# A change to a kernel

A Trainium2 kernel in Tile. Each change is traced through the code before it is run; then its result is given, and at the end why.

## The inputs

From the reference program:

~~~python
D_MODEL = 1024
BATCH = 1
SEQ = 2048
DEPTH = 1
CHUNK = 64
MEM_LEN = 256
FOX_HEADS = 8
FOX_HEAD_DIM = 64
FOX_WIDTH = FOX_HEADS * FOX_HEAD_DIM
POOL_WIDTH = D_MODEL - FOX_WIDTH
POOL_WINDOWS = (2, 4, 8, 16)
POOL_GROUPS = len(POOL_WINDOWS)
POOL_GROUP_DIM = POOL_WIDTH // POOL_GROUPS
IN_COLS = 3 * FOX_WIDTH + POOL_WIDTH + FOX_HEADS
MEM_HEADS = 4
MEM_HEAD_DIM = 128
MEM_WIDTH = MEM_HEADS * MEM_HEAD_DIM
D_FF = ((-(-8 * D_MODEL // 3) + 255) // 256) * 256
Q_BLOCK = 128
EPS = 1e-6
kernel_name = "fox_pool_hybrid_encoder"
_drawn_inputs = setup_inputs
def setup_inputs(seed: int = 0) -> dict:
    key = jax.random.key(seed)
    ks = jax.random.split(key, 24)
    f32 = jnp.float32
    D = D_MODEL
    def nrm(k, shape, fan_in):
        return jax.random.normal(k, shape, f32) * (fan_in ** -0.5)
    def gain(k, shape):
        return 1.0 + 0.05 * jax.random.normal(k, shape, f32)
    return {
        "x": jax.random.normal(ks[0], (BATCH, SEQ, D), f32),
        "mem": jax.random.normal(ks[1], (BATCH, MEM_LEN, D), f32),
        "g_mix": gain(ks[2], (DEPTH, D)),
        "w_in": nrm(ks[3], (DEPTH, D, IN_COLS), D),
        "b_forget": 3.0 + 0.5 * jax.random.normal(ks[4], (DEPTH, FOX_HEADS), f32),
        "g_q_fox": gain(ks[5], (DEPTH, FOX_HEAD_DIM)),
        "g_k_fox": gain(ks[6], (DEPTH, FOX_HEAD_DIM)),
        "w_pool": nrm(ks[7], (DEPTH, POOL_GROUPS, POOL_GROUP_DIM, POOL_GROUP_DIM), POOL_GROUP_DIM),
        "pool_scale": gain(ks[8], (DEPTH, POOL_WIDTH)),
        "w_out": nrm(ks[9], (DEPTH, D, D), D),
        "g_mem_q": gain(ks[10], (DEPTH, D)),
        "g_mem_kv": gain(ks[11], (DEPTH, D)),
        "w_mem_q": nrm(ks[12], (DEPTH, D, MEM_WIDTH), D),
        "w_mem_kv": nrm(ks[13], (DEPTH, D, 2 * MEM_WIDTH), D),
        "g_q_mem": gain(ks[14], (DEPTH, MEM_HEAD_DIM)),
        "g_k_mem": gain(ks[15], (DEPTH, MEM_HEAD_DIM)),
        "w_mem_out": nrm(ks[16], (DEPTH, MEM_WIDTH, D), MEM_WIDTH),
        "g_ffn": gain(ks[17], (DEPTH, D)),
        "w_gate_up": nrm(ks[18], (DEPTH, D, 2 * D_FF), D),
        "w_down": nrm(ks[19], (DEPTH, D_FF, D), D_FF),
    }
def setup_inputs(seed=0):
    import zlib
    import numpy as np
    out = dict(_drawn_inputs(seed))
    spreads = {}
    factors = {'g_q_fox': 6.075,
     'g_k_fox': 5.966,
     'g_mem_q': 8.0,
     'g_mem_kv': 8.0,
     'g_q_mem': 8.0,
     'g_k_mem': 8.0,
     'g_ffn': 8.0}
    for name, (base, spread) in spreads.items():
        noise = np.random.default_rng([zlib.crc32(name.encode()), seed]).standard_normal(out[name].shape)
        drawn = base * np.exp(spread * noise) if base else spread * noise
        out[name] = __import__('jax').numpy.asarray(drawn.astype(out[name].dtype))
    for name, factor in factors.items():
        out[name] = (out[name] * factor).astype(out[name].dtype)
    return out
~~~

## The kernel

This version passes the check below. Parts that the changes do not touch are left out, as marked.

~~~python
from contextlib import ExitStack
import concourse.bass as bass
import concourse.tile as tile
from concourse import mybir
from concourse.masks import make_identity
from concourse._compat import with_exitstack
F32 = mybir.dt.float32
F32R = mybir.dt.float32r
AF = mybir.ActivationFunctionType
ALU = mybir.AluOpType
AX = mybir.AxisListType
PSUM = bass.MemoryType.PSUM
DRAM = bass.MemoryType.DRAM
P = 128
S = 2048
D = 1024
KD = D // P
NT = S // P
H = 8
# ... lines 20 to 22 left out
NG = 4
MEM = 256
MH = 4
MW = MH * P
# ... lines 27 to 29 left out
BIG = 3.0e38
# ... lines 31 to 34 left out
def block_kernel(ctx: ExitStack, tc: tile.TileContext, x, xT, memT, cols, rows, w_qkvf, w_p, w_pool, w_out,
                 w_mem_q, w_mem_kv, w_mem_out, w_gu, w_down, g_ffn_row, out):
    nc = tc.nc
    EN = mybir.EngineType
    in_order = lambda *more: tc.manual_schedule(engines={EN.PE, *more})
    act, dve, pool, pe, sp = nc.scalar, nc.vector, nc.gpsimd, nc.tensor, nc.sync
    def opened(stack, name, bufs=1, **kw):
        return stack.enter_context(tc.tile_pool(name=name, bufs=bufs, reuse_waits="tile", **kw))
    def f(ap):
        return ap.bitcast(F32)
    def turned(out, src):
        return pe.transpose(out.bitcast(F32R), src, identr[:])
    def needs(inst, *others):
        for o in others:
            tc.add_manual_dep(inst.ins, o.ins.name, mybir.DependencyInfo(mybir.DependencyClass.Sync, mybir.DependencyReason.DATA))
    def sub_hi(lo, src, hi, eng=None):
        (eng or dve).tensor_tensor(out=lo, in0=src, in1=f(hi), op=ALU.subtract)
    def mm3(ps, st, mv, first, last, goes_on=False):
        (sh, sl), (mh, ml) = st, mv
        pe.matmul(ps, lhsT=sh, rhs=mh, start=first, stop=False, skip_group_check=goes_on)
        pe.matmul(ps, lhsT=sh, rhs=ml, start=False, stop=False, skip_group_check=goes_on)
        pe.matmul(ps, lhsT=sl, rhs=mh, start=False, stop=last, skip_group_check=goes_on)
    def rsqrt(outp, ms, inv_n=None):
# ... lines 58 to 68 left out
    g_mix, g_mem_q, g_mem_kv = (colt[:, 8 * i:8 * i + 8] for i in range(3))
# ... lines 70 to 74 left out
    ones = cst.tile([P, P], F32, name="ones")
# ... lines 76 to 93 left out
    h1d = [dr.tile([P, D], F32, name=f"h1d{n}") for n in range(NT)]
    h2d = [dr.tile([P, D], F32, name=f"h2d{n}") for n in range(NT)]
# ... lines 96 to 98 left out
    B = 256
# ... lines 100 to 117 left out
    def x_load(b, src=xTk, qs=range(4)):
# ... lines 119 to 126 left out
    def x_split(tiles, part=None, qs=range(4), join=True):
        for q in qs:
# ... lines 129 to 131 left out
            if part is not None:
                sq = xp.tile([P, 2, B], F32, tag="xsq", name="xsq", bufs=2)[:] if q else part
# ... lines 134 to 148 left out
        act.activation(hi, raw, AF.Copy, scale=gain)
        dve.scalar_tensor_tensor(out=lo, in0=raw, scalar=gain, in1=f(hi), op0=ALU.mult, op1=ALU.subtract)
    def split(hi, lo, raw, gain=None, eng=None):
# ... lines 152 to 161 left out
    with ExitStack() as c0:
# ... lines 163 to 172 left out
        def token_rstd(ssp, outp):
            ms = xp.tile([P, 2], F32, tag="ms", name="ms", bufs=2)
# ... lines 175 to 178 left out
        first = in_order(EN.DVE, EN.Activation, EN.Pool, EN.SP)
# ... lines 180 to 189 left out
        def split_kv(k):
            t_ = slab(k % 3, dt=F32R)
# ... lines 192 to 218 left out
        for k in range(KD):
# ... lines 220 to 230 left out
            for m in range(2):
                ms_ = slice(m * P, (m + 1) * P)
                for a in range(2):
                    as_ = slice(a * MW, (a + 1) * MW)
# ... lines 235 to 263 left out
        def mem_key_norms():
            for m in range(2):
                act.activation(msk[m][:], mks[m][:], AF.Square)
                ms = zp.tile([P, MH], F32, tag="mkms", name="mkms", bufs=2)
# ... lines 268 to 272 left out
        def mem_keys():
            for m in range(2):
                tp = tpp.tile([P, MH, P], F32, tag="tp", name="tp", bufs=3)
# ... lines 276 to 281 left out
        with ExitStack() as c1:
# ... lines 283 to 301 left out
            def normed_heads(i, z):
# ... lines 303 to 312 left out
                ms = zp.tile([P, 2 * H], F32, tag="zms", name="zms", bufs=2)
# ... lines 314 to 333 left out
            def to_heads(i, zr, qs):
                for q in qs:
                    st = zp.tile([P, 4, P], F32, tag="st", name="st", bufs=4)
                    tp = tpp.tile([P, 4, P], F32, tag="tp", name="tp", bufs=3)
# ... lines 338 to 487 left out
            project_p(*nxt, zs, range(NPRE, KD))
# ... lines 489 to 491 left out
            first.__exit__(None, None, None)
    cdr = cd[:].rearrange("(h i) t -> h (i t)", h=H)
    def load_values(h):
        v = hp.tile([P, NT, P], F32R, tag="v", name="v", bufs=2)
        sp.dma_start(f(v[:]), vd[h])
        return v
    def load_head(h, pl, queue=sp):
# ... lines 499 to 506 left out
    with xstack:
# ... lines 508 to 513 left out
        def turn_w_pool():
            tp = tpp.tile([P, NG, P], F32, tag="tp", name="tp", bufs=3)
            for g in range(NG):
                pe.transpose(tp[:, g], raw_pool[:, g], ident[:])
            for g in range(NG):
                split_gain(wpT[0][:, g], wpT[1][:, g], tp[:, g], pscale[:, g:g + 1])
        def fold_w_pool():
            for a in range(2):
                for g in range(NG):
                    ps = zpp.tile([P, 512], F32, tag="z", name="fold", bufs=4)
                    hi, lo = wop[g, a]
                    mm3(ps[:], (wpT[0][:, g], wpT[1][:, g]), (hi[:], lo[:]), True, True)
                    split(hi[:], lo[:], ps[:])
        def windows(b, pT):
            cur = pT
            mixed = pt.tile([P, NG, B], F32, tag="mixed", name="mixed")
            for st in range(NG):
# ... lines 531 to 533 left out
                dve.tensor_tensor(out=nx[:, st:, lead:], in0=cur[:, st:, lead:],
                                   in1=cur[:, st:, lead - sh:HIS + B - sh], op=ALU.add)
                dve.scalar_tensor_tensor(out=mixed[:, st], in0=nx[:, st, HIS:], scalar=1.0 / (2 * sh),
                                         in1=pT[:, st, HIS:], op0=ALU.mult, op1=ALU.subtract)
                if b == 0:
                    dve.tensor_tensor(out=mixed[:, st, :HIS], in0=nx[:, st, HIS:2 * HIS], in1=pinv[:, st],
                                      op=ALU.mult)
# ... lines 541 to 544 left out
        def mixed_parts(mixed):
# ... lines 546 to 548 left out
            sub_hi(mxl[:], mixed[:], mxh[:])
            return mxh, mxl
        def out_pool(b, mxh, mxl):
            for j in range(2):
                i = 2 * b + j
                ts = slice(j * P, (j + 1) * P)
                if b < NB - 1:
                    xr = pt.tile([P, D], F32, tag="xr", name="xr", bufs=4)[:]
                    sp.dma_start(xr, x[i * P:(i + 1) * P, :])
                else:
                    xr = x_last[:, j]
                for a in range(2):
                    ps = tpp.tile([P, 512], F32, tag="tp", name="oo", bufs=3)
                    for g in range(NG):
                        mm3(ps[:], (mxh[:, g, ts], mxl[:, g, ts]), (wop[g, a][0][:], wop[g, a][1][:]),
                            g == 0, g == NG - 1)
                    as_ = slice(a * 512, (a + 1) * 512)
                    dve.tensor_tensor(out=xr[:, as_], in0=ps[:], in1=xr[:, as_], op=ALU.add)
                (pool if b < NB - 1 else sp).dma_start(h1d[i][:], xr)
        with in_order():
            mixed, mxs, wop = {}, {}, {}
            for n in range(NB + 2):
                if 0 < n < NB:
                    hs, ls = nxt
                    zs = [zpp.tile([P, 2, B], F32, tag="z", name="zp", bufs=4) for _ in range(2)]
                    project_p(hs, ls, zs, range(KD), range(2))
# ... lines 575 to 579 left out
                    project_p(hs, ls, zs, range(KD), range(2, 4))
# ... lines 581 to 592 left out
                if n == NB:
                    lstack.close()
                    hp = opened(hps, "hp")
                    x_last = hp.tile([P, 2, D], F32, tag="v", name="xr", bufs=2)
                    sp.dma_start(x_last[:], x[(NT - 2) * P:, :].rearrange("(j p) c -> p j c", p=P))
# ... lines 598 to 621 left out
    def load_cat(i):
# ... lines 623 to 625 left out
        sp.dma_start(cats[i][2], catT[i // 4][:, i % 4 * P:(i % 4 + 1) * P].rearrange("(k p) t -> p k t", p=P))
    def split_cat(i):
        hi, lo, raw = cats[i]
        dve.tensor_copy(hi, raw)
        sub_hi(lo, raw, hi)
    with ExitStack() as c0:
        spool = opened(c0, "spool")
        tpool = opened(c0, "tpool")
# ... lines 634 to 637 left out
        def later(n, fn):
            due.append([n, fn])
        def tick():
            for e_ in due:
                e_[0] -= 1
            for e_ in [e_ for e_ in due if e_[0] <= 0]:
                due.remove(e_)
                e_[1]()
        def row_tile(b, g, dt):
            n, w_ = f"s{b}g{g}", min(1024, 512 * (b + 1) - 1024 * g)
            t_ = spool.tile([P, 4 * w_ + 2], dt, tag=n, name=n, bufs=1)
            if dt == F32R:
                dve.memset(f(t_[:, 4 * w_:]), 0.0)
            return t_[:, :4 * w_].rearrange("p (q c) -> p q c", q=4)
        def score_items(unit):
            h, b = unit["u"]
            qs, kh, kl, cb, v = unit["head"]
            unit["l"] = l = tpool.tile([P, 4, 2], F32, tag="l", name="l", bufs=4)
# ... lines 656 to 658 left out
            for q in range(4):
                i = 4 * b + q
                n = (i + 1) * P
                s = [t_[:, q] for t_ in tiles]
# ... lines 663 to 666 left out
                mx = tpool.tile([P, 5], F32, tag="mx", name="mx", bufs=8)
                for c in range(b + 1):
# ... lines 669 to 671 left out
                    ps = sps.tile([P, 512], F32, tag="s", name="sps", bufs=3)
                    for a, kk in enumerate((kh, kl)):
                        pe.matmul(ps[:, :wn], lhsT=qs[:, i * P:(i + 1) * P], rhs=kk[:, 512 * c:512 * c + wn],
                                  start=(a == 0), stop=(a == 1))
                    dve.tensor_tensor_reduce(out=s[c // 2][:, 512 * (c % 2):512 * (c % 2) + w], in0=ps[:, :w], in1=(cm[:, :w] if c == b else cb[:, cs]),
                                             scale=1.0, scalar=BIG, op0=ALU.add, op1=ALU.min, accum_out=mx[:, c:c + 1])
                    if c == b:
                        ng = mx[:, 4:5] if b else mx[:, 0:1]
                        if b:
                            later(3, lambda mx=mx, ng=ng: dve.tensor_reduce(out=ng, in_=mx[:, :b + 1], axis=AX.X,
                                                                             op=ALU.min))
                        def expo(s=s, l=l, q=q, ng=ng, n=n, g=0):
                            v_ = s[g][:, :min(1024, n - 1024 * g)]
                            unit["exps"][g].append(act.activation(v_, v_, AF.Exp, bias=ng, scale=-1.0,
                                                                  accum_out=l[:, q, g:g + 1]))
                        later(EX, expo)
                        if n > 1024:
                            later(EX + X2, lambda expo=expo: expo(g=1))
                    yield True
            later(EX + X2 + INV, lambda: inverse(unit))
        def inverse(unit):
            h, b = unit["u"]
            l = unit["l"]
            li = tpool.tile([P, 4], F32, tag="li", name="li", bufs=8)
            pool.tensor_tensor(out=li[:], in0=l[:, :, 0], in1=l[:, :, 1], op=ALU.add)
            def turned_over():
                dve.reciprocal(li[:], li[:])
                sp.dma_start(ld[4 * h + b], li[:])
                later(BACK - RECIP, lambda: inverse_back(unit))
            later(RECIP, turned_over)
        def inverse_back(unit):
            h, b = unit["u"]
            unit["lb"] = lbs = tpool.tile([P, 512], F32, tag="lbs", name="lbs", bufs=3)
            sp.dma_start(lbs[:], ld[4 * h + b].rearrange("t q -> (t q)").partition_broadcast(P))
        def finish(unit, acc):
            h, b = unit["u"]
            fo = tpool.tile([P, 512], F32, tag="fo", name="fo", bufs=3)
            if h < H - 1:
                act.copy(fo[:], acc[:])
            else:
                act.copy(fo[:DH], acc[DH:])
                dve.tensor_tensor(out=fo[:DH], in0=acc[:DH], in1=fo[:DH], op=ALU.add)
            later(SCALE, lambda: scale(unit, fo))
        def scale(unit, fo):
            h, b = unit["u"]
            rows = P if h < H - 1 else DH
            pool.tensor_tensor(out=fo[:rows].rearrange("p (q t) -> p q t", q=4), in0=fo[:rows].rearrange("p (q t) -> p q t", q=4),
                               in1=unit["lb"][:rows].rearrange("p (t q) -> p q t", q=4), op=ALU.mult)
            cat = catT[b][h * DH:(h + 1) * DH, :]
            (sp if h < H - 1 else pool).dma_start(cat, fo[:DH])
            if h < H - 1:
                later(ADDED, lambda: pool.dma_start(cat, fo[DH:], accum_op=ALU.add))
        nchunk = [0]
        def value_items(unit):
# ... lines 726 to 731 left out
            def weighted(j, qa, ph, pl):
                for pm in (ph, pl):
                    state["n"] += 1
                    pe.matmul(acc[:, qa * P:], lhsT=v[:, j, :], rhs=pm[:, qa * P:], start=state["n"] == 1,
                              stop=state["n"] == 2 * nk)
            def step(flush=False):
                for e_ in list(wait):
                    e_[0] -= 1
                    if e_[0] < 0 or flush:
                        wait.remove(e_)
                        weighted(*e_[1])
            for j in range(nk):
# ... lines 744 to 749 left out
                tp = tps.tile([P, 512], F32, tag="tp", name="tp", bufs=3)
                for q in range(q0, 4):
                    t_ = turned(tp[:, q * P:(q + 1) * P], rows[:, q, j % 8 * P:(j % 8 + 1) * P])
                    if j % 8 == 0:
                        needs(t_, exps[q])
                ph = tpool.tile([P, 512], F32R, tag="ph", name="ph", bufs=5)
                pl = tpool.tile([P, 512], F32R, tag="pl", name="pl", bufs=5)
                if qa < q0:
                    for t_ in (ph, pl):
                        pool.memset(f(t_[:, qa * P:q0 * P]), 0.0)
# ... lines 760 to 762 left out
                if nchunk[0] % SHARE == 0 and 0 < j < nk - 4 and not (h == H - 1 and b >= 2):
                    lag += 2
                    pf = tpool.tile([P, 512], F32, tag="pf", name="pf", bufs=2)
                    act.copy(pf[:], tp[:])
                    pool.tensor_tensor(out=ph[:], in0=pf[:], in1=ones[:, 0:1].to_broadcast([P, 512]), op=ALU.mult)
                    sub_hi(pl[:], pf[:], ph[:], pool)
                else:
                    act.copy(ph[:, sl], tp[:, sl])
                    sub_hi(pl[:, sl], tp[:, sl], ph[:, sl])
# ... lines 772 to 777 left out
            later(2, drain)
        heads = {0: (*head0, v0)}
        units = [dict(u=(h, b)) for h in range(H) for b in range(NT // 4)]
        def halves(pl):
            t_ = [slab(n, pl, F32R) for n in range(4)]
            return [(t_[n // 4][:, n % 4 * 512:(n % 4 + 1) * 512], t_[2 + n // 4][:, n % 4 * 512:(n % 4 + 1) * 512])
                        for n in range(8)]
        def load_w_of():
            for n, (hi, lo) in enumerate(halves(hpa)):
                g, a = n // 2, n % 2
                wof[g, a] = hi, lo
                sp.dma_start(f(lo), wod[g][:, a * 512:(a + 1) * 512])
                later(10 + 4 * n, lambda hi=hi, lo=lo: split(hi, lo, f(lo), eng=pool))
        def load_w_q():
            for n, (hi, lo) in enumerate(halves(hpb)):
                wq[n] = hi, lo
                sp.dma_start(f(lo), wqd[n // 2][n % 2 * P:(n % 2 + 1) * P, :])
                job = lambda hi=hi, lo=lo, n=n: split(hi, lo, f(lo), g_mem_q[:, n:n + 1])
                if n < 4:
                    later(8 + 3 * n, job)
                else:
                    (rest if n < 6 else last_parts).append(job)
        def all_scores():
            for un in units:
                h, b = un["u"]
                if b == 1 and h + 1 < H:
                    heads[h + 1] = load_head(h + 1, (hpa, hpb)[(h + 1) % 2])
                elif b == 1:
                    load_w_of()
                if b == 3 and h + 1 < H:
                    heads[h + 1] += (load_values(h + 1),)
                un["head"] = heads[h]
                yield from score_items(un)
            load_cat(0)
            later(4, lambda: split_cat(0))
# ... lines 813 to 831 left out
                tick()
            for job in rest:
                job()
    def viewed(pl, tag, w, eng):
        v_ = pl.tile([P, w + 16], F32R, tag=tag, name=tag, bufs=1)
        eng.memset(f(v_[:, w:]), 0.0)
        return v_[:, :w]
    def turn(bank, src, n, hi, lo, gain=None, after=None):
        for q in range(0, n, 4):
            tp = bank()
            for e_ in range(4):
                if after is None:
                    pe.transpose(tp[:, e_], src[:, q + e_], ident[:])
                else:
                    needs(turned(tp[:, e_], src[:, q + e_]), after)
            if gain is None:
                act.copy(hi(q), tp[:])
                sub_hi(lo(q), tp[:], hi(q))
            else:
                act.activation(hi(q), tp[:], AF.Copy, scale=gain)
                dve.scalar_tensor_tensor(out=lo(q), in0=tp[:], scalar=gain, in1=f(hi(q)), op0=ALU.mult,
                                         op1=ALU.subtract)
    FT = 512
    hTd = [dr.tile([KD, P, FT], F32, name=f"hTd{n}") for n in range(S // FT)]
    actd = [[dr.tile([P, FT], F32, name=f"act{t}b{n}") for n in range(S // FT)] for t in range(NF)]
    SLABS = ("x11", "x12", "s2", "s1")
    NK = NF // 2
    wsum = [{f"t{n}": dr.tile([P, FT], F32, name=f"wt{n}k{k}") for n in range(1, 5)} for k in range(NK)]
    act_sum = [[{f"s{n}": dr.tile([P, FT], F32, name=f"as{n}k{k}p{p_}") for n in range(1, 5)} for k in range(NK)]
# ... lines 861 to 865 left out
        hi, lo = (slab(2 * (n % 2) + c, (hpa, hpb)[n // 2], F32R) for c in range(2))
        ops[op] = [(hi[:, j * FT:(j + 1) * FT], lo[:, j * FT:(j + 1) * FT]) for j in range(4)]
    def token_ops(ps_, j, raw, names, eng=dve):
        x11, x12, x21, x22 = raw
        for n, x_ in enumerate(raw):
            sp.dma_start(x_, hTd[2 * ps_ + n // 2][j + 4 * (n % 2)])
        tt = lambda o, p_, q_, op, e_=dve: e_.tensor_tensor(out=o, in0=p_, in1=q_, op=op)
        def put(nm, v):
            if nm in names:
                split(*ops[nm][j], v)
            elif nm in late_d:
# ... lines 877 to 880 left out
        tt(x22, x21, x22, ALU.add)
# ... lines 882 to 891 left out
    def turn_normed(i, q, hn, tp, st, after=None):
        for e_ in range(4):
            src = hn[:, e_ * P:(e_ + 1) * P]
            if after is None:
                pe.transpose(tp[:, e_], src, ident[:])
            else:
                needs(turned(tp[:, e_], src), after)
        dve.tensor_tensor(out=st[:], in0=tp[:], in1=gffn[:, q:q + 4].unsqueeze(2).to_broadcast([P, 4, P]), op=ALU.mult)
# ... lines 900 to 904 left out
    def word_pair():
        if not places:
            places.extend(range(8))
        t_ = pair_place(places.pop(0))
        return t_[:, 0], t_[:, 1]
    def weights_raw(t, pl, tag):
        raw = pl.tile([P, KD, 2, P], F32, tag=tag, name="graw", bufs=2 if tag == "v" else 1)
        sp.dma_start(raw[:], w_gu[t].rearrange("p (k a c) -> p k a c", k=KD, a=2))
# ... lines 913 to 934 left out
        put("b22", b[1, 1])
        return w
    wwp = opened(hps, "wwp")
    wdp = opened(hps, "wdp")
    last_pair = []
    def pair_place(n):
        return (last_pair[0] if n == 7 else wwp).tile([P, 2, 512], F32R, tag=f"ww{n}", name=f"ww{n}", bufs=1)
    with ExitStack() as c0:
        ptp = opened(c0, "ptp")
        h1p = opened(c0, "h1p")
        w4 = opened(c0, "w4")
        tk = opened(c0, "tk")
        bigp = opened(c0, "bigp", space=PSUM)
        def h1t(i):
            h1 = h1p.tile([P, D], F32, tag="h1", name="h1", bufs=6)
            sp.dma_start(h1[:], h1d[i][:])
            return h1
        h1s = {}
        def load_tile(i):
            h1s[i] = h1t(i)
            for c in (i, i + 1):
                if c < NT and c not in cats:
                    load_cat(c)
                    split_cat(c)
        def out_fox(i, a):
            h1, (hi, lo, _) = h1s[i], cats[i]
            ps = bigp.tile([P, 512], F32, tag="mm", name="mmps", bufs=2)
            for g in range(NG):
                mm3(ps[:], (hi[:, g], lo[:, g]), wof[g, a], g == 0, g == NG - 1)
            as_ = slice(a * 512, (a + 1) * 512)
            dve.tensor_tensor(out=h1[:, as_], in0=ps[:], in1=h1[:, as_], op=ALU.add)
        def transposed(src, n, hi, lo, gain=None, tag="tp", after=None):
            turn(lambda: bigp.tile([P, 4, P], F32, tag=tag, name="tp2", bufs=2), src, n, hi, lo, gain, after)
        def query(h1, first=False):
            hT = wdp.tile([P, 2, KD, P], F32R, tag="wd", name="hT", bufs=1)
            hTh, hTl = hT[:, 0], hT[:, 1]
            turn_h = lambda: transposed(h1[:].rearrange("p (k d) -> p k d", k=KD), KD, lambda q: hTh[:, q:q + 4],
                                        lambda q: hTl[:, q:q + 4])
            if first:
                turn_h()
                junk = ptp.tile([P, D + 16], F32, tag="pm1", name="junk", bufs=1)[:, :D]
            else:
                junk = hTl.rearrange("p k t -> p (k t)")
            ms = tk.tile([P, 1], F32, tag="hms", name="hms", bufs=2)
            act.activation(junk, h1[:], AF.Square, scale=1.0 / 32.0, accum_out=ms[:])
            r = tk.tile([P, 1], F32, tag="hr", name="hr", bufs=3)
            rsqrt(r[:], ms[:])
            if not first:
                turn_h()
            return r, hTh, hTl
        def query_norm(r, hTh, hTl):
            ps = bigp.tile([P, 512], F32, tag="mm", name="mmps", bufs=2)
            for k in range(KD):
                mm3(ps[:], (hTh[:, k], hTl[:, k]), wq[k], k == 0, k == KD - 1)
            mqt = ptp.tile([P, MW + 16], F32, tag="mq", name="mq", bufs=1)
            mq = mqt[:, :MW].rearrange("p (h d) -> p h d", h=MH)
            act.activation(mqt[:, :MW], ps[:], AF.Copy, scale=r[:])
            sq = hp.tile([P, MH, P], F32, tag="cm", name="mqsq", bufs=3)
            act.activation(sq[:], mq, AF.Square)
            ms4 = tk.tile([P, MH], F32, tag="ms4", name="ms4", bufs=2)
            dve.tensor_reduce(out=ms4[:], in_=sq[:], axis=AX.X, op=ALU.add)
            r4 = tk.tile([P, MH], F32, tag="r4", name="r4", bufs=2)
            rsqrt(r4[:], ms4[:], 1.0 / P)
            done = pool.tensor_tensor(out=mq, in0=mq, in1=r4[:].unsqueeze(2).to_broadcast([P, MH, P]), op=ALU.mult)
            return viewed(ptp, "mq", MW, pool).rearrange("p (h d) -> p h d", h=MH), done
        def query_t(mq, done):
            mqt = pair_place(4)[:].rearrange("p a (h t) -> p a h t", h=MH)
            mqh, mql = mqt[:, 0], mqt[:, 1]
            transposed(mq, MH, lambda q: mqh, lambda q: mql, gqm[:], after=done)
            return mqh, mql
        def softmax(i, mqh, mql, late):
# ... lines 1006 to 1008 left out
            ng = tk.tile([P, MH], F32, tag="ng4", name="ng4", bufs=2)
            dve.tensor_reduce(out=ng[:], in_=sc[:], axis=AX.X, op=ALU.max, negate=True)
            pmt = ptp.tile([P, D + 16], F32, tag=f"pm{i % 2}", name="pm", bufs=1)
            pm = pmt[:, :D].rearrange("p (h m) -> p h m", h=MH)
            l4 = tk.tile([P, MH], F32, tag="l4", name="l4", bufs=2)
            for h in range(MH):
                act.activation(pm[:, h], sc[:, h], AF.Exp, bias=ng[:, h:h + 1], scale=1.0, accum_out=l4[:, h:h + 1])
            dve.reciprocal(l4[:], l4[:])
            eng = dve if late else pool
            done = eng.tensor_tensor(out=pm, in0=pm, in1=l4[:].unsqueeze(2).to_broadcast([P, MH, MEM]), op=ALU.mult)
            return viewed(ptp, f"pm{i % 2}", D, eng), done
        def weights_tm(pm, done, pTh, pTl, j):
            ts = slice(j * P, (j + 1) * P)
            transposed(pm.rearrange("p (n t) -> p n t", n=2 * MH), 2 * MH,
                       lambda q: pTh[:].rearrange("p h m t -> p (h m) t")[:, q:q + 4, ts],
                       lambda q: pTl[:].rearrange("p h m t -> p (h m) t")[:, q:q + 4, ts], tag="mo" if j else "tp",
                       after=done)
        def mem_values(pTh, pTl):
            moh, mol = (pair_place(n)[:].rearrange("p a (h t) -> p (a h) t", t=B) for n in (5, 6))
            for h2 in range(2):
                mo = bigp.tile([P, 2, B], F32, tag="mo", name="mops", bufs=2)
                for e_ in range(2):
                    h = 2 * h2 + e_
                    hs_ = slice(h * P, (h + 1) * P)
                    for m in range(2):
                        mm3(mo[:, e_], (mvh[:, m, hs_], mvl[:, m, hs_]), (pTh[:, h, m], pTl[:, h, m]), m == 0, m == 1)
                act.copy(moh[:, 2 * h2:2 * h2 + 2], mo[:])
                sub_hi(mol[:, 2 * h2:2 * h2 + 2], mo[:], moh[:, 2 * h2:2 * h2 + 2])
            return moh, mol
        def mem_out(i, h1, mo, a):
            ts = slice((i % 2) * P, (i % 2 + 1) * P)
            as_ = slice(a * 512, (a + 1) * 512)
            ps = bigp.tile([P, 512], F32, tag="mm", name="mmps", bufs=2)
            for k in range(MH):
                mm3(ps[:], (mo[0][:, k, ts], mo[1][:, k, ts]), (wm[k, a][0][:], wm[k, a][1][:]),
                    k == 0, k == MH - 1)
            dve.tensor_tensor(out=h1[:, as_], in0=ps[:], in1=h1[:, as_], op=ALU.add)
            if a == 1:
                pool.dma_start(h2d[i][:], h1[:])
                if i >= NT - LATE:
                    return
                last = i == NT - 5
                hn = (h1p.tile([P, D], F32, tag="h1", name="hn", bufs=6) if last else
                      ptp.tile([P, D + 16], F32, tag=f"pm{i % 2}", name="hn", bufs=1))[:, :D]
                ms = tk.tile([P, 1], F32, tag="fms", name="fms", bufs=2)
                act.activation(hn, h1[:], AF.Square, scale=1.0 / 32.0, accum_out=ms[:])
                r = tk.tile([P, 1], F32, tag="fr", name="fr", bufs=2)
                rsqrt(r[:], ms[:])
                done = act.activation(hn, h1[:], AF.Copy, scale=r[:])
                hns[i] = (hn, None) if last else (viewed(ptp, f"pm{i % 2}", D, pool), done)
        hns = {}
        def ffn_turn(i):
            hn, after = hns.pop(i)
            own = h1p.tile([P, KD, P], F32, tag="h1", name="hst", bufs=6) if i == NT - 5 else None
            for q in range(0, KD, 4):
                turn_normed(i, q, hn[:, q * P:(q + 4) * P], bigp.tile([P, 4, P], F32, tag="tp", name="tp2", bufs=2),
                            own[:, q:q + 4] if own is not None else hp.tile([P, 4, P], F32, tag="cm", name="hst", bufs=3),
                            after)
        def token_steps():
            for j in range(4):
                yield from token_ops(0, j, raw_in_v(j), SLABS)
        todo = token_steps()
        tokens = lambda n: [next(todo, None) for _ in range(n)]
        with in_order(EN.SP):
            qd, mqd, qtd, pmd, pts, mod = {}, {}, {}, {}, {}, {}
            load_cat(1)
            split_cat(1)
            for n in range(2):
                load_tile(n)
                for a in range(2):
                    out_fox(n, a)
            qd[0] = query(h1s[0], True)
            for job in last_parts:
                job()
            mkv = [pair_place(n)[:].rearrange("p a c -> p (a c)") for n in range(4)]
            mkh, mkl = (t_.rearrange("p (h m) -> p h m", h=MH) for t_ in mkv[:2])
            mvh, mvl = (t_.rearrange("p (m c) -> p m c", m=2) for t_ in mkv[2:])
            wm = {}
            for n in range(NT + 1):
                if n < NT:
                    mqd[n] = query_norm(*qd.pop(n))
                if n - 5 in hns and n < NT:
                    ffn_turn(n - 5)
                ahead = n < 4
                i = n + 2 if ahead else n + 1
                if i < NT and i not in h1s:
# ... lines 1095 to 1098 left out
                if n < 2:
                    for e_ in range(2 * n, 2 * n + 2):
                        sp.dma_start(f(mkv[e_]), mkvd[e_])
                elif n < 4:
                    for h in range(2 * n - 4, 2 * n - 2):
                        for a in range(2):
                            wm[h, a] = hi, lo = [w4.tile([P, 512], F32R, name=f"wm{h}{a}{c}") for c in "hl"]
                            raw = hp.tile([P, 512], F32, tag="cm", name="wmr", bufs=3)
                            sp.dma_start(raw[:], w_mem_out[h * P:(h + 1) * P, a * 512:(a + 1) * 512])
# ... lines 1108 to 1120 left out
                    pmd[i] = softmax(i, *qtd.pop(i), i >= NT - 3)
                i = n - 2
                if 0 <= i < NT:
                    if i % 2 == 0:
                        pts[i // 2] = [ptp.tile([P, MH, 2, B], F32R, tag=t, name=t, bufs=1) for t in ("pTh", "pTl")]
                    weights_tm(*pmd.pop(i), *pts[i // 2], i % 2)
                if n >= NT - 1:
                    tokens(1)
                i = n - 4
                if ahead:
                    out_fox(n + 2, 0)
                elif i < NT:
                    mem_out(i, h1s[i], mod[i // 2], 0)
                if n + 1 < NT:
                    qd[n + 1] = query(h1s[n + 1])
                if ahead:
                    out_fox(n + 2, 1)
                elif i < NT:
                    mem_out(i, h1s.pop(i), mod[i // 2], 1)
                if n < NT:
                    qtd[n] = query_t(*mqd.pop(n))
                if n >= NT - 1:
                    tokens(1)
            out_mem = lambda i, a: mem_out(i, h1s[i], mod[i // 2], a)
            out_mem(NT - 3, 0)
            tokens(1)
            weights_tm(*pmd.pop(NT - 1), *pts[NT // 2 - 1], 1)
            out_mem(NT - 3, 1)
            mod[NT // 2 - 1] = mem_values(*pts.pop(NT // 2 - 1))
# ... lines 1150 to 1156 left out
    with hps, ExitStack() as c0:
# ... lines 1158 to 1163 left out
        def late_ops():
            for op in ("s4", "s3", "x22"):
                ops[op] = [tuple(fb.tile([P, FT], F32R, tag=f"{op}{c}{j}", name=f"{op}{c}{j}", bufs=1)[:]
                                 for c in "hl") for j in range(4)]
        def load_late(op):
            late_raw[op] = [temp("xr") for _ in range(4)]
            for j in range(4):
                sp.dma_start(late_raw[op][j], hTd[1][j + 4] if op == "x22" else late_d[op][j][:])
# ... lines 1172 to 1175 left out
        def late_tile(i):
            halves = [temp("h2") for _ in range(2)]
            ms = fb.tile([P, 2], F32, tag="fms", name="fms", bufs=2)
            for a, hv in enumerate(halves):
                sp.dma_start(hv, h2d[i][:, a * FT:(a + 1) * FT])
                act.activation(bank(6 + a), hv, AF.Square, scale=1.0 / 32.0, accum_out=ms[:, a:a + 1])
            pool.tensor_tensor(out=ms[:, 0:1], in0=ms[:, 0:1], in1=ms[:, 1:2], op=ALU.add)
            r = fb.tile([P, 1], F32, tag="fr", name="fr", bufs=2)
            rsqrt(r[:], ms[:, 0:1])
            for hv in halves:
                act.activation(hv, hv, AF.Copy, scale=r[:])
            def turn_(a):
                turn_normed(i, 4 * a, halves[a], bank(6 + a).rearrange("p (k t) -> p k t", k=4),
                            fb.tile([P, 4, P], F32, tag="hst", name="hst", bufs=1))
# ... lines 1190 to 1202 left out
        def load_down(k):
            down_raw[k] = raw = wdp.tile([P, 4, FT], F32, tag="wd", name="wdr", bufs=1)
            for c in range(2):
                sp.dma_start(raw[:, 2 * c:2 * c + 2],
                             w_down[:, (2 * k + c) * P:(2 * k + c + 1) * P, :].rearrange("a p c -> p a c"))
        def act_sums(ps_, k, blocks, names):
            to = lambda nm: act_sum[ps_][k][nm]
            for nm in names:
                p_, q_, op = dict(s3=("a11", "a21", ALU.subtract), s1=("a21", "a22", ALU.add),
# ... lines 1212 to 1215 left out
        def product(ps, wop, xop, first):
            for j in range(4):
                cs = slice(j * P, (j + 1) * P)
                mm3(ps, (wop[0][:, cs], wop[1][:, cs]), ops_now[xop][j], first and j == 0, j == 3, not first)
        def gate_up(ps_, between, follow, head, turned=0):
            prev = None
            blocks = {}
            for t in range(NF + 1):
                cur = None
                if t < NF:
# ... lines 1226 to 1230 left out
                    a, b, c = (bank(3 * ((t + turned) % 2) + n) for n in range(3))
# ... lines 1232 to 1239 left out
                if prev:
# ... lines 1241 to 1244 left out
                    dve.tensor_tensor(out=prev["s3"], in0=prev["s3"], in1=g1, op=ALU.mult)
# ... lines 1246 to 1249 left out
                if cur:
                    product(c, w["b21"], "x12", True)
                    dve.tensor_tensor(out=s1, in0=c, in1=s1, op=ALU.add)
# ... lines 1253 to 1256 left out
                if prev:
                    product(prev["b"], prev["w"]["b22"], "s4", False)
                    dve.tensor_tensor(out=prev["s2"], in0=prev["b"], in1=prev["s2"], op=ALU.add)
                    dve.tensor_tensor(out=prev["s2"], in0=prev["s2"], in1=prev["s1"], op=ALU.mult)
# ... lines 1261 to 1263 left out
                if cur:
# ... lines 1265 to 1273 left out
                    dve.tensor_tensor(out=cur["s3"], in0=b, in1=cur["s3"], op=ALU.add)
                prev = cur
        def down(ps_, between):
# ... lines 1277 to 1280 left out
            as_ = lambda nm: lambda k: act_sum[ps_][k][nm][:]
            products = ((ad(0, 0), wd(0, 0), X, True, "11"), (ad(0, 1), wd(0, 1), Y, True, "11"),
                        (as_("s2"), ws("t2"), X, False, "12"), (as_("s1"), ws("t1"), Y, True, "22"),
                        (as_("s3"), ws("t3"), X, False, "22"), (as_("s4"), wd(1, 1), Y, False, "12"),
# ... lines 1285 to 1287 left out
            for n, (xs, wsrc, banks, begins, to) in enumerate(products):
                ps = [bank(m) for m in banks] if begins else held[banks]
                if begins:
                    held = {**(held if n else {}), banks: ps}
                last = n == len(products) - 1
                place = lambda j: (slice((4 * (2 * ps_ + int(to[0]) - 1) + j) * P, (4 * (2 * ps_ + int(to[0]) - 1) + j + 1) * P),
                                   slice((int(to[1]) - 1) * FT, int(to[1]) * FT))
                def part(j, k, x, w):
                    mm3(ps[j], (x[0][:, j * P:(j + 1) * P], x[1][:, j * P:(j + 1) * P]), w,
                        begins and k == 0, k == NK - 1, not begins)
                def residual(j):
                    o = temp("o")
                    rows_, cs = place(j)
                    sp.dma_start(o, h2d[rows_.start // P][:, cs])
                    return o
                def take(j, fresh):
                    o = outs[to][j]
                    dve.tensor_tensor(out=o, in0=ps[j], in1=o, op=ALU.add)
# ... lines 1306 to 1310 left out
                for k in range(NK):
# ... lines 1312 to 1317 left out
                    sp.dma_start(raw[:, m], xs(k))
                    sp.dma_start(raw[:, m + 1], wsrc(k))
# ... lines 1320 to 1323 left out
                    if last and k >= NK - TAIL:
# ... lines 1325 to 1329 left out
                    if not last or k < NK - 1:
# ... lines 1331 to 1337 left out
        with in_order(EN.SP):
# ... lines 1339 to 1358 left out
            for ps_ in range(2):
                ops_now = dict(ops)
                after = down(ps_, {20 + 14 * j: [lambda j=j: next_ops(j)] for j in range(4)} if ps_ == 0 else {})
                gate_up(ps_, early if ps_ == 0 else {}, after, head if ps_ == 0 else None, ps_)
                for _ in after:
                    pass
def _laid_out(inp):
# ... lines 1366 to 1373 left out
    gu = a["w_gate_up"][0].reshape(KD, P, 2, NF, P)
    wd = a["w_down"][0]
    cols = [col(a["g_mix"][0], 8), col(a["g_mem_q"][0], 8), col(a["g_mem_kv"][0], 8),
            col(a["pool_scale"][0], 4), col(a["g_q_mem"][0], 1), col(a["g_k_mem"][0], 1), np.zeros((P, 2), np.float32)]
    rows = [a["g_q_fox"][0], a["g_k_fox"][0], a["b_forget"][0], pinv.reshape(-1)]
    arr = {
# ... lines 1380 to 1385 left out
        "w_gu": gu.transpose(3, 1, 0, 2, 4).reshape(NF, P, KD * 2 * P),
# ... lines 1387 to 1390 left out
def kernel(**inputs):
# ... lines 1392 to 1398 left out
    args.append(nc.dram_tensor("out_0_dram", (S, D), F32, kind="ExternalOutput").ap())
# ... lines 1400 to 1402 left out
    return r.results[0]["out_0_dram"].reshape(1, S, D)
~~~

## The check

Each version is built for the chip and then run in the instruction-level simulator with its race detector on. The run must end, and the outputs must be finite and agree with the reference within bounds. A version can fail by a data race, a semaphore race, a deadlock, NaN or inf, wrong values, a read of memory that it has not written, or a refusal by the build. The simulator fills memory that was never written with NaN and refuses most reads of bytes that still belong to an earlier tile. Tile gives a tile its slot at its first write; tiles of one tag take their slots in the order in which the code first writes them, while other ready work may be reordered; a deadlock over slots is found when the kernel is built.

## Change 1, to the kernel above

~~~diff
--- before.py
+++ after.py
@@ -843,7 +843,7 @@
                 if after is None:
                     pe.transpose(tp[:, e_], src[:, q + e_], ident[:])
                 else:
-                    needs(turned(tp[:, e_], src[:, q + e_]), after)
+                    needs(turned(tp[:, e_], src[:, q + e_]), *(after if isinstance(after, tuple) else (after,)))
             if gain is None:
                 act.copy(hi(q), tp[:])
                 sub_hi(lo(q), tp[:], hi(q))
@@ -945,10 +945,22 @@
         w4 = opened(c0, "w4")
         tk = opened(c0, "tk")
         bigp = opened(c0, "bigp", space=PSUM)
+        turns_ = [0]
+        def h1_tile(name):
+            turns_[0] += 1
+            tag = f"h1{(turns_[0] - 1) % 6}"
+            return tag, h1p.tile([P, D + 16], F32, tag=tag, name=name, bufs=1)[:, :D]
+        h1tag = {}
         def h1t(i):
-            h1 = h1p.tile([P, D], F32, tag="h1", name="h1", bufs=6)
-            sp.dma_start(h1[:], h1d[i][:])
+            h1tag[i], h1 = h1_tile("h1")
+            sp.dma_start(h1, h1d[i][:])
             return h1
+        def turned_row(i):
+            v_ = viewed(h1p, h1tag[i], D, pool)
+            h1s[i] = None
+            return v_
+        def own_again(i):
+            h1s[i] = h1p.tile([P, D + 16], F32, tag=h1tag[i], name="h1", bufs=1)[:, :D]
         h1s = {}
         def load_tile(i):
             h1s[i] = h1t(i)
@@ -962,25 +974,28 @@
             for g in range(NG):
                 mm3(ps[:], (hi[:, g], lo[:, g]), wof[g, a], g == 0, g == NG - 1)
             as_ = slice(a * 512, (a + 1) * 512)
-            dve.tensor_tensor(out=h1[:, as_], in0=ps[:], in1=h1[:, as_], op=ALU.add)
+            added[i, a] = dve.tensor_tensor(out=h1[:, as_], in0=ps[:], in1=h1[:, as_], op=ALU.add)
+        added = {}
         def transposed(src, n, hi, lo, gain=None, tag="tp", after=None):
             turn(lambda: bigp.tile([P, 4, P], F32, tag=tag, name="tp2", bufs=2), src, n, hi, lo, gain, after)
-        def query(h1, first=False):
+        def query(i, first=False):
             hT = wdp.tile([P, 2, KD, P], F32R, tag="wd", name="hT", bufs=1)
             hTh, hTl = hT[:, 0], hT[:, 1]
-            turn_h = lambda: transposed(h1[:].rearrange("p (k d) -> p k d", k=KD), KD, lambda q: hTh[:, q:q + 4],
-                                        lambda q: hTl[:, q:q + 4])
+            ms = tk.tile([P, 1], F32, tag="hms", name="hms", bufs=2)
+            sq = act.activation(hTl.rearrange("p k t -> p (k t)"), h1s[i], AF.Square, scale=1.0 / 32.0, accum_out=ms[:])
+            h1 = turned_row(i)
+            turn_h = lambda: transposed(h1.rearrange("p (k d) -> p k d", k=KD), KD, lambda q: hTh[:, q:q + 4],
+                                        lambda q: hTl[:, q:q + 4], after=(added[i, 0], added[i, 1]))
             if first:
                 turn_h()
                 junk = ptp.tile([P, D + 16], F32, tag="pm1", name="junk", bufs=1)[:, :D]
             else:
                 junk = hTl.rearrange("p k t -> p (k t)")
-            ms = tk.tile([P, 1], F32, tag="hms", name="hms", bufs=2)
-            act.activation(junk, h1[:], AF.Square, scale=1.0 / 32.0, accum_out=ms[:])
             r = tk.tile([P, 1], F32, tag="hr", name="hr", bufs=3)
             rsqrt(r[:], ms[:])
             if not first:
                 turn_h()
+            own_again(i)
             return r, hTh, hTl
         def query_norm(r, hTh, hTl):
             ps = bigp.tile([P, 512], F32, tag="mm", name="mmps", bufs=2)
@@ -1044,22 +1059,22 @@
                     k == 0, k == MH - 1)
             dve.tensor_tensor(out=h1[:, as_], in0=ps[:], in1=h1[:, as_], op=ALU.add)
             if a == 1:
-                pool.dma_start(h2d[i][:], h1[:])
+                pool.dma_start(h2d[i][:], h1)
                 if i >= NT - LATE:
                     return
                 last = i == NT - 5
-                hn = (h1p.tile([P, D], F32, tag="h1", name="hn", bufs=6) if last else
-                      ptp.tile([P, D + 16], F32, tag=f"pm{i % 2}", name="hn", bufs=1))[:, :D]
+                hn = (h1_tile("hn")[1] if last else
+                      ptp.tile([P, D + 16], F32, tag=f"pm{i % 2}", name="hn", bufs=1)[:, :D])
                 ms = tk.tile([P, 1], F32, tag="fms", name="fms", bufs=2)
-                act.activation(hn, h1[:], AF.Square, scale=1.0 / 32.0, accum_out=ms[:])
+                act.activation(hn, h1, AF.Square, scale=1.0 / 32.0, accum_out=ms[:])
                 r = tk.tile([P, 1], F32, tag="fr", name="fr", bufs=2)
                 rsqrt(r[:], ms[:])
-                done = act.activation(hn, h1[:], AF.Copy, scale=r[:])
+                done = act.activation(hn, h1, AF.Copy, scale=r[:])
                 hns[i] = (hn, None) if last else (viewed(ptp, f"pm{i % 2}", D, pool), done)
         hns = {}
         def ffn_turn(i):
             hn, after = hns.pop(i)
-            own = h1p.tile([P, KD, P], F32, tag="h1", name="hst", bufs=6) if i == NT - 5 else None
+            own = h1_tile("hst")[1].rearrange("p (k t) -> p k t", k=KD) if i == NT - 5 else None
             for q in range(0, KD, 4):
                 turn_normed(i, q, hn[:, q * P:(q + 4) * P], bigp.tile([P, 4, P], F32, tag="tp", name="tp2", bufs=2),
                             own[:, q:q + 4] if own is not None else hp.tile([P, 4, P], F32, tag="cm", name="hst", bufs=3),
@@ -1077,7 +1092,7 @@
                 load_tile(n)
                 for a in range(2):
                     out_fox(n, a)
-            qd[0] = query(h1s[0], True)
+            qd[0] = query(0)
             for job in last_parts:
                 job()
             mkv = [pair_place(n)[:].rearrange("p a c -> p (a c)") for n in range(4)]
@@ -1132,7 +1147,7 @@
                 elif i < NT:
                     mem_out(i, h1s[i], mod[i // 2], 0)
                 if n + 1 < NT:
-                    qd[n + 1] = query(h1s[n + 1])
+                    qd[n + 1] = query(n + 1)
                 if ahead:
                     out_fox(n + 2, 1)
                 elif i < NT:
~~~

### Trace

1. The diff, hunk by hunk.
   - `turn`: `after` may now be a tuple, which is unpacked into `needs`.
   - `h1_tile`, `h1t`: the single tag `h1` with `bufs=6` becomes six tags `h10`..`h15` with `bufs=1`, shape [P, D+16], handed on as an AP of D columns.
   - `turned_row`: an F32R tile of the same tag through `viewed`, and `h1s[i] = None`.
   - `own_again`: a third tile of that tag, F32, stored in `h1s[i]`.
   - `out_fox`: stores its two add instructions in `added`.
   - `query`: takes an index, squares before the transposes, transposes the F32R view, then calls `own_again`.
   - `mem_out`, `ffn_turn`: `h1` is an AP; `hn` and `hst` come from `h1_tile`.
   - Callers: `query(0)` without the first flag, and `query(n + 1)`.

2. `turn`. `isinstance(after, tuple)` separates `query` from `query_t` and `weights_tm`, which pass a single instruction. `needs` takes `.ins` from each, and both entries of `added` are results of `dve.tensor_tensor`. This closes.

3. Tags and rotation. `load_tile(0)` and `load_tile(1)` take `h10` and `h11`. Trips n = 0..3 load rows 2..5 on `h12`..`h15`. At n = 4, row 5 is already in `h1s`. At n = 5 row 6 takes `h10`; row 0 had `mem_out(0, ·)` at n = 4. At n = 14 row 15 takes `h13`; row 9 finished at n = 13. `hn` for row 11 is turn 17, tag `h14`, whose row 10 finished at n = 14. `hst` is turn 18, tag `h15`, whose row 11 is stored, squared and copied in `mem_out(11, 1)` before `hst` is asked for. Each tag therefore has one live row at a time, and fixed rotation demands nothing that six shared slots did not. The call that loads a late row is among the left-out lines, but its trip is fixed by `i = n + 1`.

4. Could `h1s[i] = None` make a row load twice? The test is `i not in h1s`, and the key stays until `h1s.pop(i)` in trip i+4, when the index under test is already i+5. No second load follows.

5. Space. Each of the six slots grows by 16 floats, 64 bytes, 384 bytes in all per partition. The total cannot be formed from the printed lines, and the growth is small.

6. First and second tile of a tag. For row 1: `sp.dma_start(h1, h1d[i][:])`, two adds in `out_fox`, then the Square into `hTl`. `turned_row` calls `viewed`, whose `eng.memset(f(v_[:, w:]), 0.0)` is the view's first write and gives it the slot. With `bufs=1` it waits for the first tile's accessors: the DMA, both adds and the Square. The bytes [:, :1024] are not written under the view, so no tracked dependency ties the transposes to the adds. `needs(turned(...), added[i, 0], added[i, 1])` supplies exactly that edge. The ACT read and the PE read do not conflict. No race is found.

7. Are the adds recorded before every query? `query(0)` and `query(1)` follow the prelude's `out_fox`. `query(2)` at n = 1 follows `out_fox(2, 0)` and `out_fox(2, 1)` of n = 0. `query(5)` at n = 4 follows those of n = 3. For rows from 6 on, the `out_fox` calls are in left-out lines of the same trip. The old query also needed their result before that point, so this closes as far as the print allows.

8. Square before transposes. `hT`'s first write is now the Square into `hTl`; `turn_h` later overwrites `hTl` with `sub_hi`, tracked as a write after a write on one tile. The leftover `junk` assignment names no instruction. `ms` is written before `rsqrt` reads it. `query(0)` takes the same path, so `pm1` is no longer borrowed. Nothing breaks here.

9. Third tile. `own_again` only calls `h1p.tile(...)`; no instruction writes it there. The first instruction to touch it is in `mem_out(i, h1s[i], ..., 0)`, for row 0 at n = 4: `dve.tensor_tensor(out=h1[:, as_], in0=ps[:], in1=h1[:, as_], op=ALU.add)`. Its `out` is the tile's first write, and its `in1` is a read of the same 512 columns. Who wrote those bytes under this tile's name? Nobody: DMA and adds wrote them under the first tile, and the view wrote only its pad.

10. Does the view differ? In `viewed` a separate memset of the pad takes the slot before any read of [:, :w], so by the time of the read the slot already belongs to the new tile. `own_again` has no such memset, although its tile has the same 16 spare columns. At the add, the operand `in1` is taken in while the slot's last holder is the F32R view, and ownership changes only with the write of that same instruction. Whether a slot granted by the `out` of one instruction already covers its own `in1` is the open point; the printed lines hold no case where a tile's first write also reads it. The order itself is sound: the add waits for the view's transposes through the slot.

11. If that read is accepted, are the values right? No other tile of the tag is first written between row i's view and its `own_again` tile, since the next load on the tag is row i+6, so the bytes still hold x plus both branches. The second half, read at a = 1, comes after the slot is owned, like any viewed read. The store `pool.dma_start(h2d[i][:], h1)` reads both written halves. Values would agree.

12. Cycles over slots. The view's memset needs the Square; the transposes need the view; the third tile needs the transposes; the next load needs the third tile's readers. PE and SP are kept in code order, and each of these stands earlier in that order. No cycle appears.

13. Weighing. Races, cycles, indices and space close. The one access that no printed line covers is `in1=h1[:, as_]` in `mem_out` at a = 0, a read through a tile with no earlier write, met first for row 0 at n = 4. It meets bytes last held by the F32R view. The forecast is narrowly that this read is refused as belonging to an earlier tile; if the first write's slot covers the same instruction's input, the version passes.

Verdict before the run: it reads memory that it has not written, or goes out of bounds (chance of passing: 46 in 100).

### Result

The version read memory that it had not written, or went out of bounds.

~~~text
RuntimeError: Attempt to read data for sbuf tensor h1_11976 (id: 1807) accessed memory that's potentially conflicting with
  - h1_11890 (line 952, id: 1800)
~~~

## Trying a fix

Step 9 found it: h1_11976 (id 1807) is likely the tile of own_again, and h1_11890 (id 1800) comes from line 952, the return of h1_tile. The holder named is thus the loaded tile, not step 10's view, whose only write was its pad.

~~~diff
--- before.py
+++ after.py
@@ -960,6 +960,9 @@
             h1s[i] = None
             return v_
+        owned = {}
         def own_again(i):
-            h1s[i] = h1p.tile([P, D + 16], F32, tag=h1tag[i], name="h1", bufs=1)[:, :D]
+            own = h1p.tile([P, D + 16], F32, tag=h1tag[i], name="h1", bufs=1)
+            owned[i] = pool.memset(own[:, D:], 0.0)
+            h1s[i] = own[:, :D]
         h1s = {}
         def load_tile(i):
@@ -1058,5 +1061,5 @@
                 mm3(ps[:], (mo[0][:, k, ts], mo[1][:, k, ts]), (wm[k, a][0][:], wm[k, a][1][:]),
                     k == 0, k == MH - 1)
-            dve.tensor_tensor(out=h1[:, as_], in0=ps[:], in1=h1[:, as_], op=ALU.add)
+            needs(dve.tensor_tensor(out=h1[:, as_], in0=ps[:], in1=h1[:, as_], op=ALU.add), owned[i])
             if a == 1:
                 pool.dma_start(h2d[i][:], h1)
~~~

The pad memset becomes the third tile's first write, as in `viewed`, and waits for the view's transposes. Since it shares no bytes with the adds of `mem_out`, `needs` ties both adds to it. No space is added, and every new wait points backwards in the code. The risk is that the pad write does not license reading bytes two tiles old; the existing views read only one tile back. A pass is likelier than not. Chance of passing: 77 in 100.

The patched version read memory that it had not written, or went out of bounds.

~~~text
RuntimeError: Attempt to read data for sbuf tensor h1_11976 (id: 1807) accessed memory that's potentially conflicting with
  - h1_11890 (line 952, id: 1800)
~~~

### A second try, on top of the first

The first patch fell short: the message is unchanged, h1_11976 (1807) still meets h1_11890 (1800, line 952), so a pad write does not pass on the bytes beside it. `h1_tile` made the first tile, whose 1024 columns the load and the `out_fox` adds wrote. The view and the tile of `own_again` wrote 16 pad columns each. `in1=h1[:, as_]` in `mem_out` is thus likely still refused. The printed readers of views are PE transposes; the reader here is DVE. Change 1's `own_again` set it off. The third tile needs its data columns really written. Once the view holds the slot, no tile holds that sum, so it must be saved earlier: `turned_row` stores it in `h1d[i]`, already read by then, and `own_again` loads it back.

~~~diff
--- before.py
+++ after.py
@@ -957,12 +957,12 @@
             return h1
         def turned_row(i):
+            sp.dma_start(h1d[i][:], h1s[i])
             v_ = viewed(h1p, h1tag[i], D, pool)
             h1s[i] = None
             return v_
-        owned = {}
         def own_again(i):
             own = h1p.tile([P, D + 16], F32, tag=h1tag[i], name="h1", bufs=1)
-            owned[i] = pool.memset(own[:, D:], 0.0)
             h1s[i] = own[:, :D]
+            sp.dma_start(h1s[i], h1d[i][:])
         h1s = {}
         def load_tile(i):
@@ -1061,5 +1061,5 @@
                 mm3(ps[:], (mo[0][:, k, ts], mo[1][:, k, ts]), (wm[k, a][0][:], wm[k, a][1][:]),
                     k == 0, k == MH - 1)
-            needs(dve.tensor_tensor(out=h1[:, as_], in0=ps[:], in1=h1[:, as_], op=ALU.add), owned[i])
+            dve.tensor_tensor(out=h1[:, as_], in0=ps[:], in1=h1[:, as_], op=ALU.add)
             if a == 1:
                 pool.dma_start(h2d[i][:], h1)
~~~

The load writes all 1024 columns under the third tile's own name, so every later read meets its own bytes. It waits for the view's transposes through the slot and for the store through `h1d[i]`; float32 comes back unchanged. SP gains 32 transfers, two for each of 16 rows, each waiting only on earlier code, so no cycle appears. Left are the tracking of the rewritten `h1d` tiles and a hidden second fault; a pass is likely. Chance of passing: 80 in 100.

The patched version passed the check.

The run confirms that a load into the tile of `own_again` ends the refusal, and no second fault showed; the patched version was not run on a chip. The patch cures the fault and keeps the F32R view. It puts the same values back into the same bytes, so on a chip the reload is probably needed only to meet the check's rule. It gives up holding the row's sum on chip: each row goes to `h1d[i]` and back. Why a view's data columns may be read after a pad write, whether by PE alone, stays unproven. No other printed place needs mending.

## Why change 1 failed

The rule is the check's own: most reads are refused while the bytes still belong to an earlier tile. The first try narrows it: a pad write made before the add left the data columns with the tile whose load and adds had written them, so the slot alone did not hand them on to that read.

Before the change one tile per row, made in `h1t`, took the load, the adds of `out_fox`, the transposes and the adds of `mem_out`, so every read met bytes of its own tile.

On a chip the bytes should still hold the row, with the add behind the view's transposes through the slot, so probably only the checker objects; not run.

The trace in hindsight. Step 9 decided it: it asked who wrote the bytes under the third tile's name and found nobody. One false detail is in step 13: "bytes last held by the F32R view"; step 10 says it only of the slot, and the view wrote only columns 1024 to 1039. Step 13's "The one access that no printed line covers" is also too narrow: at a = 1 the add's `in1` reads columns 512 to 1023, which nothing had written under the third tile either. Step 11 took the owned slot to be enough for that half; in the first try the pad write had taken the slot before the add, and the read was still refused. Step 10's open point is narrowed by the first try: even a separate pad write ahead of the add did not make its `in1` readable, so the missing memset was not the difference that counted. The tag rotation recounts correctly: row 6 on `h10`, row 15 on `h13`, `hn` on `h14`, `hst` on `h15`. Steps 3 and 7 leaned on left-out lines for the loads of rows from 2 on and the adds of rows from 6 on. Step 11's correct values were not run without the reload; with it, the patched version's outputs agreed.

To carry over. When a change gives the same bytes a new tile on the same tag, ask for the first read of each of its columns whether an earlier write under that tile covers it; the input of an in-place operation is not covered by that operation's own output. If no write covers it, the read meets bytes that only an earlier tile wrote, and the check may refuse it. A memset of the pad need not cure this; here a write of the columns that are read, under the new tile, did, although the kernel's F32R views are read by PE without one.
